# A change to a kernel

A Trainium2 kernel in Tile. Each change is traced through the code before it is run; then its result is given, and at the end why.

## The inputs

From the reference program:

~~~python
D_MODEL = 1024
BATCH = 1
SEQ = 512
DEPTH = 2
GRID_W = 64
NA_HEADS = 8
NA_HEAD_DIM = 64
NA_WIDTH = NA_HEADS * NA_HEAD_DIM
NA_ROWS = 8
NA_COLS = 16
Q_BLOCK_COLS = 16
KEY_BAND_COLS = Q_BLOCK_COLS + NA_COLS
N_COL_BLOCKS = GRID_W // Q_BLOCK_COLS
F_GROUPS = 4
F_GROUP_DIM = 128
F_WIDTH = F_GROUPS * F_GROUP_DIM
IN_COLS = 3 * NA_WIDTH + F_WIDTH + 2 * D_MODEL
D_FF = 2816
RMS_EPS = 1e-6
kernel_name = "hybrid_na_fnet_macaron_encoder"
_drawn_inputs = setup_inputs
def setup_inputs(seed: int = 0) -> dict:
    key = jax.random.key(seed)
    ks = jax.random.split(key, 20)
    L, D, F = DEPTH, D_MODEL, D_FF
    def w(k, shape, fan_in, mult=1.0):
        return jax.random.normal(k, shape, jnp.float32) * (mult * fan_in ** -0.5)
    def gain(k, shape):
        return 1.0 + 0.05 * jax.random.normal(k, shape, jnp.float32)
    return {
        "x": jax.random.normal(ks[0], (BATCH, SEQ, D), jnp.float32),
        "ffn1_norm": gain(ks[1], (L, D)),
        "ffn1_w_in": w(ks[2], (L, D, 2 * F), D),
        "ffn1_w_out": w(ks[3], (L, F, D), F),
        "mix_norm": gain(ks[4], (L, D)),
        "mix_w_in": w(ks[5], (L, D, IN_COLS), D),
        "mix_gate_bias": 0.1 * jax.random.normal(ks[6], (L, 2, D), jnp.float32),
        "na_rpb": 0.5 * jax.random.normal(ks[7], (L, NA_HEADS, 2 * NA_ROWS - 1, 2 * NA_COLS - 1), jnp.float32),
        "na_w_out": w(ks[8], (L, NA_WIDTH, D), NA_WIDTH),
        "f_w_out": w(ks[9], (L, F_WIDTH, D), F_WIDTH),
        "mix_w_o": w(ks[10], (L, D, D), D),
        "ffn2_norm": gain(ks[11], (L, D)),
        "ffn2_w_in": w(ks[12], (L, D, 2 * F), D),
        "ffn2_w_out": w(ks[13], (L, F, D), F),
        "final_norm": gain(ks[14], (D,)),
    }
def setup_inputs(seed=0):
    import zlib
    import numpy as np
    out = dict(_drawn_inputs(seed))
    spreads = {}
    factors = {'mix_gate_bias': 2.792}
    for name, (base, spread) in spreads.items():
        noise = np.random.default_rng([zlib.crc32(name.encode()), seed]).standard_normal(out[name].shape)
        drawn = base * np.exp(spread * noise) if base else spread * noise
        out[name] = __import__('jax').numpy.asarray(drawn.astype(out[name].dtype))
    for name, factor in factors.items():
        out[name] = (out[name] * factor).astype(out[name].dtype)
    return out
~~~

## The kernel

This version passes the check below. Parts that the changes do not touch are left out, as marked.

~~~python
from contextlib import ExitStack, nullcontext
import numpy as np
import concourse.bass as bass
import concourse.tile as tile
from concourse import mybir
from concourse._compat import with_exitstack
F32 = mybir.dt.float32
F32R = mybir.dt.float32r
BF16 = mybir.dt.bfloat16
I32 = mybir.dt.int32
U16 = mybir.dt.uint16
AF = mybir.ActivationFunctionType
ALU = mybir.AluOpType
AX = mybir.AxisListType
P = 128
D = 1024
T = 512
# ... lines 18 to 31 left out
NB = 5
CHUNK = (((0, 1, 10), (2, 3, 4, 5), (6, 7, 8, 9)), ((11, 12, 13), (14, 15, 16, 17), (18, 19, 20, 21)))
PLACE = {f: (h, c, i) for h in range(2) for c in range(3) for i, f in enumerate(CHUNK[h][c])}
def _granules():
    names, at = [], {}
    def put(*key):
        at[key] = len(names)
        names.append(key)
    for l in range(L):
        for w in (1, 2):
            s = (l, w)
            for g in range(4):
                put(s, *(("cl", g) if s == (0, 1) else ("h" + "abcd"[g], 0, 0)))
            for j in range(NB):
                for g in range(2):
                    put(s, "a", j, g)
                for g in range(2):
                    put(s, "c", j, g)
                    put(s, "d", j, g)
                for g in range(2):
                    put(s, "b", j, g)
            for q in "abcd":
                for c in range(3):
                    for g in range(2):
                        put(s, "o" + q, c, g)
            if w == 1:
                s = (l, 0)
                for q in "abcd":
                    for g in range(2):
                        put(s, "u" + q, 0, g)
                for name, n in (("qk", 8), ("f", 4)):
                    for g in range(n):
                        put(s, name, g)
                for i in range(2):
                    for g in range(2):
                        put(s, "n", i, g)
                    for q in "acdb":
                        for g in range(2):
                            put(s, "g" + q, i, g)
                for q in "acdb":
                    for g in range(2):
                        put(s, "w" + q, 0, g)
    return names, at
GRAN, GRAN_AT = _granules()
@with_exitstack
def encoder_kernel(
    ctx: ExitStack, tc: tile.TileContext, xin, xtr, wst, gains, gfin, gbias, bias_in, dft, chan, ident_in, rot, out
):
    nc = tc.nc
    V, S, G, PE = nc.vector, nc.scalar, nc.gpsimd, nc.tensor
    cp = ctx.enter_context(tc.tile_pool(name="cp", bufs=1))
    sp = ctx.enter_context(tc.tile_pool(name="sp", bufs=1))
    np_ = ctx.enter_context(tc.tile_pool(name="np", bufs=1))
    wp = ctx.enter_context(tc.tile_pool(name="wp", bufs=1))
    kp = ctx.enter_context(tc.tile_pool(name="kp", bufs=1))
    pp = ctx.enter_context(tc.tile_pool(name="pp", bufs=8, space=bass.MemoryType.PSUM))
    dp = ctx.enter_context(tc.tile_pool(name="dp", bufs=2, space=bass.MemoryType.DRAM))
    uid = [0]
    def nm(s):
        uid[0] += 1
        return f"{s}_{uid[0]}"
    def slot(dt=F32, s="k", shape=(4, 256)):
        return kp.tile([P, *shape], dt, tag="k", name=nm(s), bufs=23)
    def hilo(s):
        t = slot(F32R, s, (2, T))
        return t[:, 0, :], t[:, 1, :]
    def bank(s="ps"):
        return pp.tile([P, T], F32, tag="ps", name=nm(s))
    def pair(s="ps"):
        return [bank(s), bank(s)]
    x = cp.tile([P, TB, D], F32, tag="x", name="x")
    gn = cp.tile([P, 6 * DT], F32, tag="gn", name="gn")
    idents = cp.tile([P, 2, P], F32, tag="ident", name="ident")
    ident, mirror = idents[:, 0, :], idents[:, 1, :]
    ones = cp.tile([P, 1], F32, tag="ones", name="ones")
    warm = slot(BF16, "warm", (T,))
    V.memset(warm, 0.0)
    V.memset(ones, 1.0)
    S.activation(sp.tile([P, 8], F32, tag="sq", name=nm("sq"), bufs=2)[:, 0:1], ones, AF.Tanh)
    pw = bank()
# ... lines 112 to 122 stand in the diff
                if self.plus:
                    G.dma_start(out=self.t, in_=wst[GRAN_AT[self.plus]][:, 0 : self.n], accum_op=ALU.add)
    class Item:
        def __init__(self, raw, add=None, neg=False, stage=0, parts=1, pieces=1, then=None):
            self.raw, self.add, self.neg, self.stage, self.parts = raw, add, neg, stage, parts
            self.pieces, self.then = pieces, then
        def load(self):
            self.raw.load(self.pieces)
            if self.add:
                self.add.load()
        def summed(self):
            if self.add:
                V.tensor_tensor(self.raw.t, self.raw.t, self.add.t, ALU.add)
                self.add = None
        def prep_high(self):
            n, t = self.raw.n, self.raw.t
            hi, lo = [wp.tile([P, 1024], F32R, tag=s, name=nm(s), bufs=3)[:, 0:n] for s in ("whi", "wlo")]
            S.activation(hi, t, AF.Copy)
            self.out = (hi, lo)
            def low():
                self.last = V.tensor_tensor(lo, t, hi.bitcast(F32), ALU.subtract)
            return low
        def prep(self, nxt):
            n = self.raw.n
            hi = wp.tile([P, 1024], F32R, tag="whi", name=nm("whi"), bufs=3)[:, 0:n]
            lo = wp.tile([P, 1024], F32R, tag="wlo", name=nm("wlo"), bufs=3)[:, 0:n]
            t = self.raw.t
            self.summed()
            if self.neg:
                S.activation(hi, t, AF.Copy, scale=-1.0)
                self.last = V.scalar_tensor_tensor(lo, t, -1.0, hi.bitcast(F32), ALU.mult, ALU.subtract)
            else:
                for c in range(0, n, n // self.parts):
                    cs = slice(c, c + n // self.parts)
                    S.activation(hi[:, cs], t[:, cs], AF.Copy)
                    if nxt:
                        nxt.summed()
                    self.last = V.tensor_tensor(lo[:, cs], t[:, cs], hi[:, cs].bitcast(F32), ALU.subtract)
            if self.then:
                G.dma_start(out=t, in_=wst[GRAN_AT[self.then]][:, 0:n], accum_op=ALU.add)
            self.out = (hi, lo)
    def stage_items():
# ... lines 165 to 176 stand in the diff
                at.remove((2, 2))
                at.insert(at.index((7, 2)), (2, 2))
            for m, g in at:
                a, b, c, d = [r[q][g] for q in "abcd"]
                if m == 1:
                    add(a, neg=True)
                elif m == 2:
                    add(b)
                elif m == 3:
                    add(d, None if dma else b)
                elif m == 4:
                    add(d2[g])
                elif m == 5:
                    add(d)
                elif m == 6:
                    add(d, a, then=b.key if dma else None)
                else:
                    add(c)
                for key in (behind or {}).get(m, ()) if g == len(sizes) - 1 else ():
                    add(Raw(key))
        def out_sizes(c):
            return (1024, 512) if c == 0 else (1024, 1024)
        def ffn(s):
            first = not items
            if first:
                for g in range(4):
                    add(Raw((s, "cl", g)), parts=2 if g < 2 else 1, pieces=2 if g == 0 else 1)
# ... lines 204 to 213 stand in the diff
            s = (l, 0)
            two = (1024, 1024)
            qk = [(s, "qk", g) for g in range(8)]
            strassen(s, lambda q: "u" + q, 0, two, (1, 5, 6, 2, 3, 7, 4), True, behind={5: qk[0:1], 6: qk[1:2], 2: qk[2:3], 3: qk[3:4], 7: qk[4:5]})
            for key in qk[5:] + [(s, "f", g) for g in range(4)]:
                add(Raw(key))
            st += 1
            for g in range(2):
                add(Raw((s, "n", 0, g)))
            st += 1
            for i in range(2):
                strassen(s, lambda q: "g" + q, i, two, ORDER, True)
            for g in range(2):
                add(Raw((s, "n", 1, g)))
            strassen(s, lambda q: "w" + q, 0, two, ORDER, True)
            ffn((l, 2))
        return items
    class Stream:
        def __init__(self):
            self.items = stage_items()
            self.pos = self.loaded = self.prepped = 0
            self.stage = 0
            self.depth = FETCH
# ... lines 237 to 242 stand in the diff
            n = len(self.items)
            while self.prepped < min(to, n) and self.items[self.prepped].stage <= self.stage:
                self.fetch(self.prepped + self.depth)
                ahead = self.items[self.prepped + 1 : min(self.prepped + 2, self.loaded)]
                self.items[self.prepped].prep(ahead[0] if ahead else None)
                self.prepped += 1
        def prep_high(self):
            self.fetch(self.prepped + self.depth)
            self.prepped += 1
            return self.items[self.prepped - 1].prep_high()
        def enter(self, stage):
            self.stage = stage
            self.fetch(self.prepped + self.depth)
        def finish_stage(self):
            self.prep(len(self.items))
        def next(self, ahead=AHEAD):
            self.prep(self.pos + 1 + ahead)
            it = self.items[self.pos]
            self.pos += 1
# ... lines 262 to 267 stand in the diff
        PE.matmul(ps, ll, rh, start=False, stop=stop, skip_group_check=again)
    def split(hi, lo, src, scale=None):
        if scale is None:
            S.activation(hi, src, AF.Copy)
            V.tensor_tensor(lo, src, hi.bitcast(F32), ALU.subtract)
            return
        S.activation(hi, src, AF.Copy, scale=scale)
        V.scalar_tensor_tensor(lo, src, scale, hi.bitcast(F32), ALU.mult, ALU.subtract)
    def small(s, n=8):
        return sp.tile([P, 8], F32, tag=s, name=nm(s), bufs=2)[:, 0:n]
    def rsqrt(ms, n):
        r, t = small("r", n), small("rt", n)
        V.tensor_single_scalar(t.bitcast(I32), ms.bitcast(I32), 1, ALU.logical_shift_right)
        V.tensor_scalar(r.bitcast(I32), t.bitcast(I32), -1.0, float(0x5F3759DF), ALU.mult, ALU.add)
        for _ in range(3):
            V.tensor_tensor(t, r, r, ALU.mult)
            V.scalar_tensor_tensor(t, t, -0.5, ms, ALU.mult, ALU.mult)
            V.scalar_tensor_tensor(r, t, 1.5, r, ALU.add, ALU.mult)
        return r
    def apart(z):
        s, t = slot(U16, "zs", (2, 4, 2, P)), slot(U16, "zt", (2, 4, 256))
        words = z.bitcast(U16).rearrange("p b (q f h) -> p h q b f", q=4, h=2)
        for h in range(2):
            S.activation(s[:, h], words[:, h], AF.Copy)
        nc.sync.dma_start_transpose(
            out=t.rearrange("p h q (b t) -> p (h q b) t", b=2), in_=s.rearrange("p h q b f -> p (h q b f)")
        )
        return t
    def joined_words(to, t):
        to = to.bitcast(U16).rearrange("p i (t w) -> p w i t", w=2)
        for w in range(2):
            S.activation(to[:, w], t[:, w], AF.Copy)
    class Norm:
        def __init__(self, idx):
            self.idx = idx
            self.mix = idx % 3 == 1
            self.ssq = small("ssq")
            self.inv = {}
            self.raw = {}
            self.due = []
            self.h = [None, None]
            self.l = [None, None]
        def squares(self, i, j, bs=(0, 1)):
            for tb in [2 * j + b for b in bs]:
                junk = sp.tile([P, T], BF16, tag="junk", name=nm("junk"), bufs=2)
                k = 4 * i + tb
                S.activation(junk, x[:, tb, i * T : (i + 1) * T], AF.Square, accum_out=self.ssq[:, k : k + 1])
        def tiles(self, i):
            if self.h[i] is None:
                self.h[i] = np_.tile([P, 4, T], F32R, tag="xh", name=nm("xh"), bufs=2)
                self.l[i] = np_.tile([P, 4, T], F32R, tag="xl", name=nm("xl"), bufs=2)
        def given(self, i, k, src):
            self.tiles(i)
            g = self.gain(4 * i + k)
            split(self.h[i][:, k, :], self.l[i][:, k, :], src, g)
            for j in range(2):
                if (i, j) not in self.raw:
                    self.raw[i, j] = slot(F32, "xr")
                V.tensor_scalar(self.raw[i, j][:, k, :], src[:, j * 256 : (j + 1) * 256], g, None, ALU.mult)
        def later(self, *quads):
            self.due += quads
        def settle(self):
            while self.due:
                self.quad(*self.due.pop(0))
        def quad(self, i, j):
            self.quad_high(i, j)()
        def quad_high(self, i, j):
            self.tiles(i)
            js = slice(j * 256, (j + 1) * 256)
            hq, lq = self.h[i][:, :, js], self.l[i][:, :, js]
            raw = self.raw[i, j] = slot(F32, "xr")
            for k2 in range(2):
                tr = bank("tr").rearrange("p (a b) -> p a b", a=2)
                for k in range(2):
                    d = (4 * i + 2 * k2 + k) * P
                    for b in range(2):
                        PE.transpose(tr[:, k, b * P : (b + 1) * P], x[:, 2 * j + b, d : d + P], ident)
                for k in range(2):
                    kt = 2 * k2 + k
                    S.activation(raw[:, kt, :], tr[:, k, :], AF.Copy, scale=self.gain(4 * i + kt))
            S.activation(hq, raw, AF.Copy)
            return lambda: V.tensor_tensor(lq, raw, hq.bitcast(F32), ALU.subtract)
        def gain(self, kt):
            c = self.idx * DT + kt
# ... lines 352 to 412 left out
        def spread(self, R):
            row = dp.tile([T], F32, tag="row", name=nm("row"))
# ... lines 415 to 419 left out
        for ps, lh, ll, rh, _, start, _ in parts:
            PE.matmul(ps, lh, rh, start=start, stop=False, skip_group_check=again)
            PE.matmul(ps, ll, rh, start=False, stop=False, skip_group_check=again)
        for ps, lh, _, _, rl, _, stop in parts:
            PE.matmul(ps, lh, rl, start=False, stop=stop, skip_group_check=again)
    def product(ps, acts, kts, start, stop=True, again=False, hook=None, by_block=False, ahead=AHEAD):
        h, l, off = acts
        n = (len(kts) + 1) // 2
        def granule(i, w, b):
            res = []
            for k, kt in enumerate(kts[2 * i : 2 * i + 2]):
# ... lines 431 to 483 left out
    def combos(norm, t4):
        norm.tiles(0)
        norm.tiles(1)
        raw, hx, lx = norm.raw, norm.h, norm.l
# ... lines 488 to 490 left out
        def combine(m):
# ... lines 492 to 497 left out
            V.tensor_tensor(raw[p], raw[a], raw[b], op)
# ... lines 499 to 502 left out
            S.activation(h, raw[p], AF.Copy)
            yield
            V.tensor_tensor(l, raw[p], h.bitcast(F32), ALU.subtract)
            yield
        return acts, combine
    def stage_ffn(norm, nxt, late):
        hx, lx = norm.h, norm.l
        at = {}
# ... lines 511 to 514 left out
        def to_at(a, j, f0, n):
            for q in range(0, n, 2):
# ... lines 517 to 524 left out
                else:
                    for k, (h, c, i) in enumerate(places):
                        S.activation(at_tile(h, j, c)[:, i, :], tr[:, k, :], AF.Copy)
        raw = norm.raw
        first = norm.idx == 0
# ... lines 530 to 545 left out
        if first:
# ... lines 547 to 555 left out
            with tc.manual_schedule(engines={mybir.EngineType.DVE, mybir.EngineType.Activation}):
                b11, b12, b21, b22 = raw[0, 0], raw[0, 1], raw[1, 0], raw[1, 1]
# ... lines 558 to 619 left out
        def update(ps, i, j, sign, bs=(0, 1)):
# ... lines 621 to 687 left out
            norm.spread(R)
            product(pa, acts[6], K4, False, again=True)
            s2 = snap(pa)
            combine(7)
            product_T(ha, acts[6], False)
            h2 = snap_T(ha)
            pc = pair("C")
            product(pc, acts[2], K4, True)
            less(pc, s1)
            combine(4)
            z1 = gate(s1, 0)
            product(pa, acts[7], K4, False, again=True)
            hc = bank("hC")
            product_T(hc, acts[2], True)
            less_T(hc, h1)
            r1 = half_gate(h1, 0)
            less(pa, sb)
            product_T(ha, acts[7], False)
            less_T(ha, hsb)
            product(pb, acts[3], K4, False, again=True)
            less(pb, s2)
            z2 = gate(s2, 1)
            times(z2, [sb[:, 0, :], sb[:, 1, :]], 1)
            product_T(hb, acts[3], False)
            less_T(hb, h2)
            r2 = half_gate(h2, 1)
            half_times(h2, r2, hsb, hsb, 1)
            halves(z2, 1, f0)
            product(pa, acts[4], K4, False, again=True)
            times(z1, pa, 0)
            halves(z1, 0, f0)
            product_T(ha, acts[4], False)
            half_times(h1, r1, ha.rearrange("p (m t) -> p m t", m=2), h2, 0)
        if not first:
            R = slot(F32, "R", (2, T))[:, 0, :]
            first_block()
        for jb in range(0 if first else 1, NB):
            f0 = 2 + 4 * jb
            if first and jb == 0:
                with tc.manual_schedule(engines={mybir.EngineType.DVE, mybir.EngineType.Activation}):
                    pa = pair("A")
                    product(pa, acts[1], K4, True)
                    for j in range(2):
                        t = snap(pcl[j])
                        pcl[j] = [t[:, 0, :], t[:, 1, :]]
                    s1 = snap(pa)
                    second(s1)
                    pb = pair("B")
                    product(pb, acts[5], K4, True)
                    sb = snap(pb)
                    norm.rstd()
            else:
                pa, pb, s1, sb = two(jb)
                settle_at()
            product(pa, acts[6], K4, False, again=True)
            s2 = snap(pa)
            settle_at()
            if turned:
                joined()
            if jb or not first:
                second(s1)
            else:
                plain_out()
            z1 = gate(s1, 0)
            product(pa, acts[7], K4, False, again=True)
            if turned:
                joined()
            less(pa, sb)
            product(pb, acts[3], K4, False, again=True)
            less(pb, s2)
            if jb == NB - 1:
                make(0)
                make(1)
            z2 = gate(s2, 1)
            times(z2, [sb[:, 0, :], sb[:, 1, :]], 1)
            halves(z2, 1, f0)
            if jb == NB - 1:
                make(2)
            product(pa, acts[4], K4, False, again=True)
            times(z1, pa, 0)
# ... lines 768 to 773 stand in the diff
            if i:
                make(i + 1)
            key = {6: 1, 4: 7}.get(m, m)
            if key not in ps:
                ps[key] = pair(f"o{key}")
            if m == 4 and c == 0 and nxt.mix:
                make(i + 2)
                ws.finish_stage()
                swap_pools(1)
            product(
                ps[key], made.pop(i), list(range(len(CHUNK[0][c]))), c == 0 and m in (1, 2, 3, 5, 7), c == 2,
                m in (4, 6), by_block=late and i == len(steps) - 1,
            )
            if i == 0:
                settle_at()
            if i == 3:
                turned.reverse()
                joined()
            if i == 5:
                joined()
            if m == 4 and c == 0 and not late:
                with tc.manual_schedule(engines={mybir.EngineType.DVE, mybir.EngineType.Activation}):
                    make(i + 2)
                    nxt.quad(1, 1)
                    if nxt.mix:
                        nxt.low01 = nxt.quad_high(0, 1)
# ... lines 800 to 806 stand in the diff
            if m == 4 and c == 0 and late:
                gf[0] = slot(F32, "gf", (D,))
                nc.sync.dma_start(out=gf[0], in_=bass.AP(tensor=gfin.tensor, offset=gfin.offset, ap=[[0, P], [1, D]]))
                ready = nxt.inverses(2)
                next(ready)
                next(ready)
                ends = nxt.terms()
            if m == 4 and c == 1 and late:
                for _ in ready:
                    pass
            if c < 2:
                continue
            if m == 1:
                update(ps[1], 0, 0, -1)
            elif m == 2:
                update(ps[2], 0, 0, 1)
                nxt.squares(0, 0)
            elif m == 5:
                update(ps[5], 0, 1, 1)
                update(ps[5], 1, 1, -1)
            elif m == 6:
                update(ps[1], 1, 1, 1)
            elif m == 7:
                update(ps[7], 1, 1, 1)
                nxt.squares(1, 1)
            elif m == 3:
                update(ps[1], 0, 1, -1)
                update(ps[3], 0, 1, 1)
                nxt.squares(0, 1)
                if late:
                    make(i + 3)
            elif late:
                with (
                    tc.issue_after(ws.items[-1].last.ins),
                    tc.manual_schedule(engines={mybir.EngineType.DVE, mybir.EngineType.Activation}),
                ):
                    gained(2, 0)
                    gained(2, 1)
                    scaled(nxt, 2)
                    root = [nxt.inverse(b, *ends[b]) for b in range(2)]
                    update(ps[7], 1, 0, 1, (0,))
                    nxt.squares(1, 0, (0,))
                    next(root[0])
                    gained(3, 0)
                    gained(3, 1)
                    scaled(nxt, 3)
                    gained(0, 0)
                    gained(1, 0)
                    update(ps[7], 1, 0, 1, (1,))
                    nxt.squares(1, 0, (1,))
                    next(root[1])
                    next(root[0])
                    next(root[0])
                    half_scaled(nxt, 0, 0)
                    whole(nxt, 0, 1)
                    next(root[1])
                    next(root[1])
                    half_scaled(nxt, 1, 0)
                    whole(nxt, 1, 1)
            else:
                update(ps[7], 1, 0, 1)
                if not nxt.mix:
                    nxt.squares(1, 0)
                nxt.later((1, 0))
    gf = [None]
    ob = {}
    def half(tb, i=None):
        c = slice(0, D) if i is None else slice(i * T, (i + 1) * T)
        return ob[tb][:, c], x[:, tb, c], gf[0][:, c], out[:, tb, c]
    def gained(tb, i):
        if tb not in ob:
            ob[tb] = slot(F32, "o", (D,))
        o_, v, g, _ = half(tb, i)
        V.tensor_tensor(o_, v, g, ALU.mult)
    def scaled(norm, tb):
        o_, _, _, to = half(tb)
        S.activation(o_, o_, AF.Copy, scale=norm.inv[tb])
        nc.sync.dma_start(out=to, in_=o_)
    def half_scaled(norm, tb, i):
        o_, _, _, to = half(tb, i)
        S.activation(o_, o_, AF.Copy, scale=norm.inv[tb])
        S.dma_start(out=to, in_=o_)
    def whole(norm, tb, i):
        if tb not in ob:
            ob[tb] = slot(F32, "o", (D,))
# ... lines 892 to 894 left out
    def stage_mixer(l, norm, nxt):
        mp = mix_pool[0]
        mir = mp.tile([P, P], F32R, tag="mir", name=nm("mir"), bufs=1)
        def tmp(dt=F32, s="x"):
            return mp.tile([P, T], dt, tag="tmp", name=nm(s), bufs=11)
        ch = mp.tile([P, 2, 2, P], F32R, tag="ch", name=nm("ch"), bufs=1)
        R = mp.tile([P, T], F32, tag="R", name=nm("R"), bufs=1)
# ... lines 902 to 952 left out
        def proj_UV():
# ... lines 954 to 967 left out
            ws.items[ws.prepped + 1].summed()
# ... lines 969 to 1023 left out
            for i, low_of in enumerate(ue):
# ... lines 1025 to 1038 left out
        def rotated(ps, hook=None):
# ... lines 1040 to 1074 left out
        def bias_for(hp):
            bms[hp] = []
            for e in range(2):
                res = mp.tile([P, 3, 256], F32, tag="bm", name=nm("bm"), bufs=4)
                nc.sync.dma_start(out=res, in_=bias_in[(l * NH + 2 * hp + e)])
                bms[hp].append(res)
        def att_scores(i):
# ... lines 1082 to 1084 left out
            for jj in range(2):
# ... lines 1086 to 1088 left out
                for i, (a, b) in enumerate(((qh, kh), (qh, kl), (ql, kh))):
# ... lines 1090 to 1095 left out
        class Probs:
            def __init__(self, i, ps):
                self.i, self.ps, self.s = i, ps, [tmp(s="s"), tmp(s="s")]
                self.nmx, self.sm, self.rs = [
                    sp.tile([P, 4], F32, tag=t, name=nm(t), bufs=4) for t in ("nmx", "sm", "rs")
                ]
# ... lines 1102 to 1132 left out
        def kept(ts):
# ... lines 1134 to 1261 left out
        def f_copy(i, tb, ps, by_act=False):
# ... lines 1263 to 1270 left out
        with tc.manual_schedule(engines={mybir.EngineType.DVE, mybir.EngineType.Activation}):
            with tc.manual_schedule(engines={mybir.EngineType.PE}):
# ... lines 1273 to 1346 left out
                pt_ = {0: kept(ts[0:2]), 1: kept(ts[2:4])}
# ... lines 1348 to 1373 left out
                vch = dict(enumerate((vt[0], vs[0], vt[1], vs[1], vt[2], vs[2], vt[3])))
# ... lines 1375 to 1380 left out
                pt_[2] = kept(ts[0:2])
# ... lines 1382 to 1384 left out
                pt_[3] = kept(ts[2:4])
# ... lines 1386 to 1413 left out
                pt_[4] = kept(ts[0:2])
# ... lines 1415 to 1421 left out
                pt_[5] = kept(ts[2:4])
# ... lines 1423 to 1449 left out
                pt_[6] = kept(ts[0:2])
                att_split(4, po[0])
                att_split(5, po[1])
                pt_[7] = kept(ts[2:4])
# ... lines 1454 to 1491 left out
        def behind_weights():
            return tc.issue_after(ws.items[ws.prepped - 1].last.ins)
# ... lines 1494 to 1554 left out
    def put(ps, i, j, sign, bs=(0, 1)):
# ... lines 1556 to 1560 left out
    def ffn_raw(n):
        return scope_pool[0].tile([P, 1024], F32, tag="raw", name=nm("raw"), bufs=9)[:, 0:n]
    def mix_raw(n):
        return slot(F32, "raw", (1024,))
    scope_pool = [None]
    def swap_pools(kind, fetch=True):
# ... lines 1567 to 1569 left out
        name = nm("stage")
        scope_pool[0] = scope[0].enter_context(tc.tile_pool(name=name, bufs=1, reuse_waits="tile"))
        if kind:
            mix_pool[0] = scope_pool[0]
            raw_pool[0] = mix_raw
        else:
            raw_pool[0] = ffn_raw
# ... lines 1577 to 1581 left out
    with tc.manual_schedule(engines={mybir.EngineType.SP}):
        for kts in ((0,), (1,), (2, 3), (4, 5), (6, 7)):
# ... lines 1584 to 1586 left out
            for k, kt in enumerate(kts):
# ... lines 1588 to 1610 left out
def _weights(g):
    wst = np.zeros((len(GRAN), P, 1024), np.float32)
    for l in range(L):
# ... lines 1614 to 1640 left out
        for i, z in enumerate(_qk_granules(wi)):
# ... lines 1642 to 1690 left out
    return dft, chan, np.eye(P, dtype=np.float32), rot
def kernel(**inputs):
    import concourse.bacc as _bacc
    from concourse.bass_utils import run_bass_kernel_spmd as _run
    g = {k: np.asarray(v) for k, v in inputs.items()}
# ... lines 1696 to 1710 left out
    arrays = {f"in_{k}_dram": v for k, v in arrays.items()}
    args = [nc.dram_tensor(k, v.shape, F32, kind="ExternalInput").ap() for k, v in arrays.items()]
# ... lines 1713 to 1719 left out
~~~

## The check

Each version is built for the chip and then run in the instruction-level simulator with its race detector on. The run must end, and the outputs must be finite and agree with the reference within bounds. A version can fail by a data race, a semaphore race, a deadlock, NaN or inf, wrong values, a read of memory that it has not written, or a refusal by the build. The simulator fills memory that was never written with NaN and refuses most reads of bytes that still belong to an earlier tile. Tile gives a tile its slot at its first write; tiles of one tag take their slots in the order in which the code first writes them, while other ready work may be reordered; a deadlock over slots is found when the kernel is built. The race detector takes semaphore waits and drains, with what follows from them, as order. Queue order serves between TensorE's matmuls and transposes, except in the row-tile case below; on another engine it does not order a compute instruction's write after an earlier compute instruction's read, whatever the distance. It also counts as data races, when nothing orders them, two engines on one PSUM bank and 32-partition quadrant, reads included; two matmuls from different row tiles of one tiling mode into one bank and quadrant; and two Pool instructions in which different Q7 cores both read or both write the same 16 partitions, the cores being counted from each operand's start partition. A wait on an engine's compute instruction covers its earlier compute instructions. Most reads of SBUF or PSUM bytes last written under another tensor's name are refused, padding included.

## Change 1, to the kernel above

~~~diff
--- before.py
+++ after.py
@@ -112,11 +112,11 @@
     for _ in range(WARM):
         PE.matmul(pw, warm[:, 0:P], warm, start=True, stop=True)
     class Raw:
-        def __init__(self, key, n=1024, plus=None):
-            self.key, self.n, self.plus, self.t = key, n, plus, None
+        def __init__(self, key, n=1024, plus=None, home=None):
+            self.key, self.n, self.plus, self.home, self.t = key, n, plus, home, None
         def load(self, parts=1):
             if self.t is None:
-                self.t = raw_pool[0](self.n)
+                self.t = homes[0](*self.home, self.n) if self.home else raw_pool[0](self.n)
                 for c in range(0, self.n, self.n // parts):
                     cs = slice(c, c + self.n // parts)
                     nc.sync.dma_start(out=self.t[:, cs], in_=wst[GRAN_AT[self.key]][:, cs])
@@ -165,12 +165,14 @@
         items, st = [], 0
         def add(*a, **k):
             items.append(Item(*a, stage=st, **k))
-        def strassen(s, name, idx, sizes, order, dma=False, behind=None):
+        def strassen(s, name, idx, sizes, order, dma=False, behind=None, kept=None):
             def key(q, g):
                 return (s, name(q), idx, g) if g < 2 else (s, "h" + q, idx, 0)
             r = {}
             for q, q2 in (("a", None), ("b", None), ("c", "a"), ("d", "c")):
                 r[q] = [Raw(key(q, g), n, q2 and key(q2, g)) for g, n in enumerate(sizes)]
+            if kept:
+                r["b"] = kept
             d2 = [Raw(key("d", g), n) for g, n in enumerate(sizes)]
             at = [(m, g) for m in order for g in range(len(sizes))]
             if len(sizes) == 3:
@@ -204,10 +206,13 @@
             for j in range(NB):
                 order = (1, 2, 5, 6, 7, 3, 4) if first and j == 0 else (1, 5, 6, 2, 7, 3, 4)
                 strassen(s, lambda q: q, j, (1024,) * (2 if first or j else 3), order)
+            kept = [
+                [Raw((s, "ob", c, g), n, home=(c, g)) for g, n in enumerate(out_sizes(c))] for c in range(3)
+            ]
             for order in ((1,), (2,), (5, 6, 7, 3), (4,)):
                 for c in range(3):
                     summed = s == (L - 1, 2) and c == 2
-                    strassen(s, lambda q: "o" + q, c, out_sizes(c), order, summed)
+                    strassen(s, lambda q: "o" + q, c, out_sizes(c), order, summed, kept=kept[c])
         for l in range(L):
             ffn((l, 1))
             st += 1
@@ -237,6 +242,8 @@
         def fetch(self, to):
             n = len(self.items)
             while self.loaded < min(to, n) and self.items[self.loaded].stage <= self.stage:
+                if self.items[self.loaded].raw.home and not homes[0]:
+                    break
                 self.items[self.loaded].load()
                 self.loaded += 1
         def prep(self, to):
@@ -262,6 +269,7 @@
             return it.out
     ws = Stream()
     raw_pool = [None]
+    homes = [None]
     def mm3(ps, lh, ll, rh, rl, start, stop, again=False):
         PE.matmul(ps, lh, rh, start=start, stop=False, skip_group_check=again)
         PE.matmul(ps, lh, rl, start=False, stop=False, skip_group_check=again)
@@ -768,6 +776,8 @@
             halves(z1, 0, f0)
         if late or nxt.mix:
             tc.keep_in_program_order(S.activation(small("sq", 1), ones, AF.Sqrt))
+        kept = [np_.tile([P, 4, T], F32, tag=t, name=nm("ob"), bufs=2) for t in ("xh", "xh", "xl")]
+        homes[0] = lambda c, g, n: kept[c][:, 2 * g : 2 * g + n // T, :].rearrange("p k t -> p (k t)")
         ps = {}
         for i, (m, c, _) in enumerate(steps):
             make(i)
@@ -800,7 +810,9 @@
                     else:
                         nxt.quad(0, 1)
             make(i + 2)
-            if i == 6 and not late:
+            if i == 6:
+                homes[0] = None
+            if i == 10 and not late:
                 nxt.quad(0, 0)
             if m == 4 and c == (0 if late else 1):
                 update(ps[1], 1, 0, 1)
~~~

### Trace

1. Hunks in order.
- `Raw` gains `home`; `load` takes its tile from `homes[0](*self.home, self.n)` in place of `raw_pool[0]`.
- `strassen` gains `kept`, which replaces `r["b"]`.
- `ffn` builds six shared "ob" `Raw` objects, (c, g), once for all four orders, so each is loaded once.
- `fetch` stops at an item whose `raw.home` is set while `homes[0]` is None.
- `homes = [None]` is added.
- `stage_ffn` makes three F32 tiles [P, 4, T] in `np_`, tags "xh", "xh", "xl", `bufs=2`, and sets `homes[0]`.
- `homes[0]` is reset at `i == 6`; `nxt.quad(0, 0)` moves from step 6 to step 10.

2. Steps of the out loop. The orders `(1,), (2,), (5, 6, 7, 3), (4,)` over c = 0..2 give 21 steps, two items each. The line that builds `steps` is left out; the item order gives:
- i = 0..2: m = 1.
- i = 3..5: m = 2.
- c = 0: i = 6..9 (m = 5, 6, 7, 3); c = 1: i = 10..13; c = 2: i = 14..17.
- i = 18..20: m = 4.

The b block is used by `add(b)` at m = 2 and by `add(d, None if dma else b)` at m = 3. So `kept[0]` is last read for step 9, `kept[1]` for step 13, and `kept[2]` for step 17 (in the late stage `summed` is true for c = 2, so b is not added there).

3. Shapes of the homes. With T = 512, `n // T` is 2 for n = 1024 and 1 for n = 512. (0,0) takes k 0:2, (0,1) takes k 2:3, and c = 1, 2 take 0:2 and 2:4. Each slice is contiguous and flattens to n words, and g = 0, 1 do not overlap. Row k = 3 of `kept[0]` is neither written nor read. An F32 destination from F32 `wst` on `nc.sync` needs no cast. F32 and F32R tiles of [P, 4, T] are both 8 KiB per partition, so the slots do not grow.

4. Is b intact on its second use? `prep` reads `t` into `hi` and `lo` and writes `t` only through `summed` (into `self.raw.t`, which is d) or `then` (d again). `Raw` for b has `plus=None`. At m = 3, `self.add.load()` finds `self.t` set and skips. b therefore holds the loaded granule at m = 3.

5. Can the `break` starve `prep`? `homes[0]` is set before the loop. The first home item is out item 6 (step 3). Before the loop, `pos` is at most out item 0 and `prep` reaches `pos + 1 + AHEAD`. AHEAD and FETCH are left out. Unless AHEAD is 5 or more, no unloaded home item is prepared early. At step 5 `next` has prepared item 11, the last home item, so all six are loaded before the reset at `i == 6`. Later out items have d or c as `raw`, whose `home` is None, so `fetch` continues. The reset makes the next `ffn` stop again at its own home items.

6. Slots for `kept`. "xh" has two slots, held by `norm.h[0]` and `norm.h[1]`; "xl" likewise. `kept[0]` and `kept[1]` take both "xh" slots and `kept[2]` one "xl" slot, each at its first DMA write, after the last reader of the norm tile. Do those readers depend on something behind the blocked loads? The printed readers are the up-projection products, `product(pa, acts[4], ...)` last, all written before the `kept` line, with weights loaded earlier in the stream. `make(0..2)` is left out; in the old code `nxt.quad(0, 0)` at step 6 already reused these slots. The loads wait only for earlier work.

7. The next norm's tiles. `nxt.quad(0, 0)` calls `tiles(0)`, making `h[0]` ("xh") and `l[0]` ("xl"). The write order on "xh" is `kept[0]`, `kept[1]`, `nxt.h[0]`, `nxt.h[1]`. `S.activation(hq, raw, AF.Copy)` needs a slot freed by `kept[0]`. Its last reader is `V.tensor_tensor(self.raw.t, self.raw.t, self.add.t, ALU.add)` for step 9, emitted no later than step 9's `next`. The quad now stands at step 10, after that reader: no cycle. At step 6 it would have stood before it, which explains the move. `l[0]` takes the second "xl" slot, freed by the norm.

8. `nxt.quad(1, 1)` at step 18 calls `tiles(1)`: `h[1]` needs `kept[1]` released (step 13), `l[1]` needs `kept[2]` released (step 17). Both readers are emitted before step 18, so the `manual_schedule` block on DVE and ACT waits only on earlier instructions. `nxt.later((1, 0))` comes after that. In the late stage no quad is printed; `inverses` and `terms` are left out.

9. Does the moved quad read the right x? `quad(0, 0)` transposes `x[:, 0:2, 0:512]`. The printed writers of that block are `update(ps[1], 0, 0, -1)` at step 2 and `update(ps[2], 0, 0, 1)` at step 5. Steps 6..10 have c < 2 and hit `continue`; `update(ps[1], 1, 0, 1)` waits for m = 4. The values at step 10 equal those at step 6.

10. PSUM at step 10. The tag "ps" has 8 banks. `pair("o2")` is last read by the update at step 5. m = 6 maps to key 1 and m = 4 to key 7. At step 6 the live pairs were o1 and o5 (4 banks). o7 is first written at step 8 and o3 at step 9. At step 10 the live pairs are o1, o5, o7, o3: 8 banks, all of them.
- o1 is read at steps 15, 17 and 19.
- o5 accumulates until c = 2 and is read by `update(ps[5], 0, 1, 1)` and `update(ps[5], 1, 1, -1)` at step 14, the first release.
- o3 is released at step 17, o7 at step 20.

`quad_high` makes `tr = bank("tr")` twice, and its first write comes after o3's in code order. It has no free bank until step 14's updates end.

11. Is that wait a cycle? The quad is outside a `manual_schedule` block in the printed lines, so other ready work may pass it. Steps 11..14 write no new "ps" tile in the printed loop, since all keys already exist in `ps`. The quad also takes `raw = slot(F32, "xr")`, tag "k", first written by the ACT copy out of `tr`. Tiles of one tag are first written in code order, so every later "k" tile waits behind `raw`. `make(i + 2)` at steps 11 and 12 builds the activation operands `made[13]` and `made[14]` for `product`. Its body is left out, as is whether it takes "k" slots. The printed pools offer `slot`/`hilo` as the allocator for split F32R operands, and step 14's product consumes `made.pop(14)`. If `make(14)` takes a "k" tile, the chain is: `raw` waits on `tr`, `tr` on release of o5, o5 on step 14's matmuls, those on `made[14]`, which waits behind `raw`.

12. Weighing. Shapes, dtype, reuse of b, the stream gate and the "xh"/"xl" slot order close by steps 3 to 8, and the values by step 9. The finding is step 10: the moved quad asks for a ninth bank while eight are held, in every non-late `stage_ffn`, where the old position left four free. Printed lines make the stall certain; it becomes a cycle through the "k" order of step 11, whose allocation line is unseen. A slot cycle is found at build, before any race or value fault could appear. The forecast is a deadlock over slots.

Verdict before the run: it deadlocks (chance of passing: 30 in 100).

### Result

The version deadlocked.

~~~text
DeadlockException: Deadlock detected!
Tile tr_452_2363 (needed by I-2364, InstMatmult from kernel.py::352) is waiting for a slot of tag 'ps' of pool 'pp' (bufs=8); all of that tag's slots are held by o1_356_1922, o1_357_1923, o3_432_2280, o3_433_2281, o5_405_2168, o5_406_2169, o7_423_2243, o7_424_2244.
Tile whi_472_2480 (needed by I-2482, InstActivation from kernel.py::157) is waiting for a slot of tag 'whi' of pool 'wp' (bufs=3); all of that tag's slots are held by whi_463_2424, whi_465_2441, whi_469_2462.
Tile raw_487_2566 (needed by I-2567, InstDMACopy from kernel.py::122) is waiting for a slot of tag 'raw' of pool 'stage_4' (bufs=9); all of that tag's slots are held by raw_436_2298, raw_441_2317, raw_454_2379, raw_457_2397, raw_462_2421, raw_471_2478, raw_476_2502, raw_479_2521, raw_484_2548.
If the tiles on a line above must be live at the same time, raise bufs= for their tag or give some of them another tag.
  line 1726, in kernel: with tile.TileContext(nc) as tc:
~~~

## Trying a fix

Step 10 found it: `tr_452_2363` is the moved quad's ninth request, while o1, o3, o5 and o7 hold all eight "ps" banks. The quad must follow the first release, step 14's `update(ps[5], ...)` calls, which also keeps it behind the `kept[0]` reader of step 9.

~~~diff
--- before.py
+++ after.py
@@ -813,6 +813,4 @@
             if i == 6:
                 homes[0] = None
-            if i == 10 and not late:
-                nxt.quad(0, 0)
             if m == 4 and c == (0 if late else 1):
                 update(ps[1], 1, 0, 1)
@@ -837,4 +835,6 @@
                 update(ps[5], 0, 1, 1)
                 update(ps[5], 1, 1, -1)
+                if not late:
+                    nxt.quad(0, 0)
             elif m == 6:
                 update(ps[1], 1, 1, 1)
~~~

After step 14's two updates, o5's two banks serve both `tr` tiles, and `h[0]` follows the last use of `kept[0]`, so the quad waits only on earlier code. The x block is unchanged since step 5. Steps 15 to 17 open no new pair. Remaining risks are left-out lines: "k" slots taken by `make`, and home loads in later stages that the deadlock hid. The quad holds its "k" tile for less time than before, so passing is likely. Chance of passing: 82 in 100.

The patched version passed the check.

The pass confirms that moving the quad behind `update(ps[5], 1, 1, -1)` cures the slot deadlock; the patched version was not run on a chip. All six home granules stay. Against the kernel before the change, the quad stands eight steps later. The cause's "must follow the first release" is too strong: banks are free at steps 6 to 8. That `make` takes "k" slots is a guess at left-out lines.

## Why change 1 failed

The deciding rule comes from the code: `pp` has `bufs=8`, each key's `pair` holds two banks until its last `update`, and a further tile gets a slot only after a release. Before the change the quad stood at `i == 6`, behind two open pairs and ahead of the first writes of `o7` and `o3`.

On a chip. The build stops while the instructions are being ordered, so no program exists and nothing reaches a chip.

The trace in hindsight. The forecast was right, and step 10 decided it. Its count of open pairs and its release points, steps 14, 17 and 20, recount correctly.

Step 11 closed the cycle by a guess, through tag "k" and the left-out `make`. The message lists only "ps", "whi" and "raw" waits, each for a tag whose slots are all held, so it neither confirms nor excludes a wait for order within "k". Step 2 inferred `steps`, step 5 rested on the unprinted AHEAD and FETCH, and step 6 on `make`.

Step 6 overstates its precedent: the old `nxt.quad(0, 0)` took one "xh" and one "xl" slot through `tiles(0)`, while `kept` takes both "xh" slots. No "xh" or "xl" wait is reported, as steps 6 to 8 expected. The patched version keeps all six home granules and passed, which bears out the reuse of b in step 4. The values of step 9 were not run with the quad at step 10; they were with the quad at step 14, where the x block is still the same.

To carry over. When a call that takes PSUM tiles moves to a later step of a loop, count the accumulator tiles of the same tag that are open at the new step against `bufs`. If none is free, check whether the first release depends on work written after the moved call.
